# Re-timing of the small-projection thread, the pair marks and the transposed rope tables in the cooperative PE schedule

A Trainium2 kernel in Tile, reviewed for correctness before it was run.

## The reference

~~~python
import jax, jax.numpy as jnp
from jax import lax
import numpy as np
D_MODEL = 1024
BATCH = 1
SEQ = 512
DEPTH = 2
HEAD_DIM = 64
BLOCK_Q = 128
ROPE_THETA = 10000.0
EPS = 1e-6
N_BRANCH = 3
FOX_HEADS = 8
FOX_WIDTH = FOX_HEADS * HEAD_DIM
DSA_HEADS = 8
DSA_WIDTH = DSA_HEADS * HEAD_DIM
DSA_KV_RANK = 128
IDX_HEADS = 8
IDX_DIM = 64
DSA_TOPK_MAX = 256
SB_HEADS = 8
SB_WIDTH = SB_HEADS * HEAD_DIM
IN_SIZES = (FOX_WIDTH, FOX_WIDTH, FOX_WIDTH, FOX_HEADS, FOX_WIDTH,
            DSA_WIDTH, DSA_KV_RANK, IDX_HEADS * IDX_DIM, IDX_DIM, IDX_HEADS, DSA_WIDTH,
            SB_WIDTH, SB_WIDTH, SB_WIDTH, SB_WIDTH,
            N_BRANCH * D_MODEL)
N_IN = sum(IN_SIZES)
kernel_name = "hybrid_fox_dsa_stickbreak_gated_block"
def rms_norm(x, g):
    x32 = x.astype(jnp.float32)
    y = x32 * lax.rsqrt(jnp.mean(x32 * x32, axis=-1, keepdims=True) + EPS)
    return (y * g.astype(jnp.float32)).astype(x.dtype)
def rope(x, positions):
    half = x.shape[-1] // 2
    inv_freq = ROPE_THETA ** (-jnp.arange(half, dtype=jnp.float32) / half)
    ang = positions.astype(jnp.float32)[..., None] * inv_freq
    if x.ndim == 4:
        ang = ang[:, :, None, :]
    cos, sin = jnp.cos(ang), jnp.sin(ang)
    x32 = x.astype(jnp.float32)
    x1, x2 = x32[..., :half], x32[..., half:]
    return jnp.concatenate([x1 * cos - x2 * sin, x2 * cos + x1 * sin], axis=-1).astype(x.dtype)
def fox_attention(q, k, v, log_f):
    S, d = q.shape[1], q.shape[3]
    scale = d ** -0.5
    F = jnp.cumsum(log_f, axis=1).transpose(0, 2, 1)
    outs = []
    for i in range(S // BLOCK_Q):
        q0, q1 = i * BLOCK_Q, (i + 1) * BLOCK_Q
        s = jnp.einsum('bqhd,bkhd->bhqk', q[:, q0:q1], k[:, :q1]).astype(jnp.float32) * scale
        bias = F[:, :, q0:q1, None] - F[:, :, None, :q1]
        mask = jnp.arange(q0, q1)[:, None] >= jnp.arange(q1)[None, :]
        p = jax.nn.softmax(jnp.where(mask, s + bias, -jnp.inf), axis=-1)
        outs.append(jnp.einsum('bhqk,bkhd->bqhd', p.astype(v.dtype), v[:, :q1]))
    return jnp.concatenate(outs, axis=1)
def dsa_attention(q, k, v, iq, ik, iw, k_top):
    S, d = q.shape[1], q.shape[3]
    scale = d ** -0.5
    idx_scale = IDX_DIM ** -0.5
    gather = jax.vmap(lambda a, i: a[i])
    outs = []
    for i in range(S // BLOCK_Q):
        q0, q1 = i * BLOCK_Q, (i + 1) * BLOCK_Q
        kend = max(q1, k_top)
        qpos = jnp.arange(q0, q1)
        si = jnp.einsum('bqhd,bkd->bqhk', iq[:, q0:q1], ik[:, :kend]).astype(jnp.float32) * idx_scale
        score = jnp.einsum('bqhk,bqh->bqk', jax.nn.relu(si), iw[:, q0:q1].astype(jnp.float32))
        score = jnp.where(jnp.arange(kend)[None, None, :] <= qpos[None, :, None], score, -jnp.inf)
        _, sel = lax.top_k(score, k_top)
        valid = sel <= qpos[None, :, None]
        k_sel = gather(k, sel)
        v_sel = gather(v, sel)
        s = jnp.einsum('bqhd,bqkd->bqhk', q[:, q0:q1], k_sel).astype(jnp.float32) * scale
        p = jax.nn.softmax(jnp.where(valid[:, :, None, :], s, -jnp.inf), axis=-1)
        outs.append(jnp.einsum('bqhk,bqkd->bqhd', p.astype(v.dtype), v_sel))
    return jnp.concatenate(outs, axis=1)
def stick_breaking_attention(q, k, v):
    S, d = q.shape[1], q.shape[3]
    scale = d ** -0.5
    outs = []
    for i in range(S // BLOCK_Q):
        q0, q1 = i * BLOCK_Q, (i + 1) * BLOCK_Q
        z = jnp.einsum('bqhd,bkhd->bhqk', q[:, q0:q1], k[:, :q1]).astype(jnp.float32) * scale
        mask = jnp.arange(q0, q1)[:, None] > jnp.arange(q1)[None, :]
        log_1m = jnp.where(mask, jax.nn.log_sigmoid(-z), 0.0)
        between = lax.cumsum(log_1m, axis=3, reverse=True) - log_1m
        a = jnp.where(mask, jnp.exp(jax.nn.log_sigmoid(z) + between), 0.0)
        outs.append(jnp.einsum('bhqk,bkhd->bqhd', a.astype(v.dtype), v[:, :q1]))
    return jnp.concatenate(outs, axis=1)
def mixer_layer(x, c, positions, w_ada, b_ada, g_norm, w_in, b_fgt, g_kv, w_kv_up,
                w_br_fox, w_br_dsa, w_br_sb, w_out):
    B, S, _ = x.shape
    k_top = min(DSA_TOPK_MAX, S // 4)
    mod = jax.nn.silu(c) @ w_ada + b_ada
    shift, scale, gate = jnp.split(mod, 3, axis=-1)
    h = rms_norm(x, g_norm) * (1.0 + scale[:, None, :]) + shift[:, None, :]
    z = h @ w_in
    points = [int(p) for p in np.cumsum(IN_SIZES)[:-1]]
    (fq, fk, fv, ff, fg,
     dq, dckv, diq, dik, diw, dg,
     sq, sk, sv, sg, merge) = jnp.split(z, points, axis=-1)
    heads = lambda t, n: t.reshape(B, S, n, HEAD_DIM)
    log_f = jax.nn.log_sigmoid((ff + b_fgt).astype(jnp.float32))
    y_fox = fox_attention(heads(fq, FOX_HEADS), heads(fk, FOX_HEADS), heads(fv, FOX_HEADS), log_f)
    y_fox = y_fox.reshape(B, S, FOX_WIDTH) * jax.nn.silu(fg)
    kv = rms_norm(dckv, g_kv) @ w_kv_up
    dk, dv = kv[..., :HEAD_DIM], kv[..., HEAD_DIM:]
    q_d = rope(heads(dq, DSA_HEADS), positions)
    dk = rope(dk, positions)
    iq = rope(diq.reshape(B, S, IDX_HEADS, IDX_DIM), positions)
    ik = rope(dik, positions)
    iw = diw * (IDX_HEADS ** -0.5)
    y_dsa = dsa_attention(q_d, dk, dv, iq, ik, iw, k_top)
    y_dsa = y_dsa.reshape(B, S, DSA_WIDTH) * jax.nn.silu(dg)
    y_sb = stick_breaking_attention(heads(sq, SB_HEADS), heads(sk, SB_HEADS), heads(sv, SB_HEADS))
    y_sb = y_sb.reshape(B, S, SB_WIDTH) * jax.nn.silu(sg)
    m_fox, m_dsa, m_sb = jnp.split(jax.nn.sigmoid(merge), N_BRANCH, axis=-1)
    mixed = m_fox * (y_fox @ w_br_fox) + m_dsa * (y_dsa @ w_br_dsa) + m_sb * (y_sb @ w_br_sb)
    return x + gate[:, None, :] * (mixed @ w_out)
def setup_inputs(seed: int = 0) -> dict:
    key = jax.random.key(seed)
    ks = jax.random.split(key, 16)
    nrm = lambda k, shape, s: jax.random.normal(k, shape, jnp.float32) * s
    D = D_MODEL
    x = nrm(ks[0], (BATCH, SEQ, D), 1.0)
    c = nrm(ks[1], (BATCH, D), 1.0)
    offsets = jax.random.randint(ks[2], (BATCH, 1), 0, SEQ, dtype=jnp.int32)
    positions = jnp.arange(SEQ, dtype=jnp.int32)[None, :] + offsets
    return {
        "x": x,
        "c": c,
        "positions": positions,
        "w_ada": nrm(ks[3], (DEPTH, D, 3 * D), 0.5 * D ** -0.5),
        "b_ada": nrm(ks[4], (DEPTH, 3 * D), 0.02),
        "g_norm": 1.0 + nrm(ks[5], (DEPTH, D), 0.02),
        "w_in": nrm(ks[6], (DEPTH, D, N_IN), D ** -0.5),
        "b_fgt": 2.0 + nrm(ks[7], (DEPTH, FOX_HEADS), 0.5),
        "g_kv": 1.0 + nrm(ks[8], (DEPTH, DSA_KV_RANK), 0.02),
        "w_kv_up": nrm(ks[9], (DEPTH, DSA_KV_RANK, 2 * HEAD_DIM), DSA_KV_RANK ** -0.5),
        "w_br_fox": nrm(ks[10], (DEPTH, FOX_WIDTH, D), FOX_WIDTH ** -0.5),
        "w_br_dsa": nrm(ks[11], (DEPTH, DSA_WIDTH, D), DSA_WIDTH ** -0.5),
        "w_br_sb": nrm(ks[12], (DEPTH, SB_WIDTH, D), SB_WIDTH ** -0.5),
        "w_out": nrm(ks[13], (DEPTH, D, D), D ** -0.5),
        "g_final": 1.0 + nrm(ks[14], (D,), 0.02),
    }
def reference(x, c, positions, w_ada, b_ada, g_norm, w_in, b_fgt, g_kv, w_kv_up,
              w_br_fox, w_br_dsa, w_br_sb, w_out, g_final):
    for l in range(DEPTH):
        x = mixer_layer(x, c, positions, w_ada[l], b_ada[l], g_norm[l], w_in[l], b_fgt[l],
                        g_kv[l], w_kv_up[l], w_br_fox[l], w_br_dsa[l], w_br_sb[l], w_out[l])
    return rms_norm(x, g_final)
_drawn_inputs = setup_inputs
def setup_inputs(seed=0):
    import zlib
    import numpy as np
    out = dict(_drawn_inputs(seed))
    spreads = {}
    factors = {'b_ada': 4.034, 'g_norm': 8.0, 'b_fgt': 2.985, 'g_kv': 8.0, 'g_final': 2.876}
    for name, (base, spread) in spreads.items():
        noise = np.random.default_rng([zlib.crc32(name.encode()), seed]).standard_normal(out[name].shape)
        drawn = base * np.exp(spread * noise) if base else spread * noise
        out[name] = __import__('jax').numpy.asarray(drawn.astype(out[name].dtype))
    for name, factor in factors.items():
        out[name] = (out[name] * factor).astype(out[name].dtype)
    return out
~~~

## The kernel before

This version passed the check below.

Parts that the change does not touch are left out, as marked.

~~~python
from contextlib import ExitStack
from collections import deque
from itertools import chain
import numpy as np
import concourse.bass as bass
import concourse.tile as tile
from concourse import mybir
from concourse.masks import make_identity
from concourse._compat import with_exitstack
F32 = mybir.dt.float32
F32R = mybir.dt.float32r
I32 = mybir.dt.int32
AF = mybir.ActivationFunctionType
ALU = mybir.AluOpType
P = 128
D = 1024
S = 512
KC = D // P
NB = S // P
NH = 8
HD = 64
DEPTH = 2
EPS = 1e-6
BIG = 1.0e30
SENT = -2.0e38
NEG = -3.0e38
O_FQ, O_FK, O_FV, O_FF, O_FG = 0, 512, 1024, 1536, 1544
O_DQ, O_DCKV, O_DIQ, O_DIK, O_DG = 2056, 2568, 2696, 3208, 3280
O_SQ, O_SK, O_SV, O_SG, O_MERGE = 3792, 4304, 4816, 5328, 5840
NSM = 208
class Trunk:
    def __init__(self, ctx, tc, args):
# ... lines 33 to 35 left out
        self.sb = ctx.enter_context(tc.tile_pool(name="sb", bufs=1))
        self.pp = ctx.enter_context(tc.tile_pool(name="pp", bufs=1, space=bass.MemoryType.PSUM))
        self.dr = ctx.enter_context(tc.tile_pool(name="dr", bufs=1, space=bass.MemoryType.DRAM))
# ... lines 39 to 43 left out
    def t(self, shape, dt, tag, bufs=1):
        self.n += 1
        return self.sb.tile(shape, dt, tag=tag, name=f"{tag}_{self.n}", bufs=bufs)
    def ps(self, tag, shape=(P, 512)):
        self.n += 1
        bufs = {"g": 3, "t": 4, "a": 1}[tag]
        return self.pp.tile(list(shape), F32, tag="p" + tag, name=f"p{tag}_{self.n}", bufs=bufs)
# ... lines 51 to 53 left out
    def tp(self, o, i, n=P):
        self.now += 0.109
        self.nc.tensor.transpose(o, i, self.ident[:n, :n])
    def mark(self, key, us=0.0):
        self.ready[key] = self.now + us
    def has(self, *key):
        return lambda: self.ready.get(key, 1e9) <= self.now
    def spawn(self, gen, us=0.0):
        self.threads.append([self.now + us, gen])
    def poll(self):
# ... lines 64 to 245 left out
    def ada(self, l, part, out, gap):
        out[part] = m = self.t([P, 8], F32, f"mod{part}", 2)
        for b in range(4):
# ... lines 249 to 256 left out
            self.ada_end(l, part, b, 256, acc, m, "t")
        self.mark(("ada", l, part), 2.0)
    def rstd(self, out, ssq, n):
        nc = self.nc
# ... lines 261 to 303 left out
        for o in outs:
            nc.vector.tensor_tensor(o, t1, t2, ALU.add)
    def stack_q(self, qs, srcs, scale):
        half = (slice(0, 64), slice(64, 128))
        for i, (q, s) in enumerate(zip(qs, srcs)):
            a = half[i % 2]
            self.hi(q[a, :], s[a, :], scale)
        for i, (q, s) in enumerate(zip(qs, srcs)):
            a, b = half[i % 2], half[1 - i % 2]
            self.lo(q[b, :], s[a, :], q[a, :], scale)
    def stack_k(self, src, tags=(("kh", 5), ("kl", 5))):
        pt = self.ps("t")
        for tb in range(NB):
            self.tp(pt[:, tb * P:(tb + 1) * P], src[:, tb, :])
        kh, kl = [self.t([P, S], F32R, *x) for x in tags]
        self.hi(kh, pt)
        self.lo(kl, pt, kh)
        return kh, kl
    def small_raw(self, l, j):
        raw = self.t([P, 4, NSM], F32, "raw", 3)
        for dst, col, n in ((0, O_DCKV, 128), (128, O_DIK, 72), (200, O_FF, 8)):
            self.nc.sync.dma_start(raw[:, :, dst:dst + n],
                                   self.a["w_in"][l, j * 512:(j + 1) * 512, col:col + n].rearrange("(k p) n -> p k n", p=P))
        return raw
    def small_load(self, l, j):
        return self.split(self.small_raw(l, j))
    def small_take(self, sms, ps):
        sms.append(self.t([P, 2, NSM], F32, "tm", 2))
        self.nc.scalar.copy(sms[-1], ps[:, :2 * NSM].rearrange("p (t n) -> p t n", t=2))
    def small_post(self, l, sms):
        nc = self.nc
        wk = self.t([P, 1, P], F32, "y", 8)
        nc.sync.dma_start(wk[:, 0, :], self.a["w_kv_up"][l])
        wh = self.t([P, P], F32R, "pr0", 2)
        wl = self.t([P, P], F32R, "pr0", 2)
        self.hi(wh, wk[:, 0, :])
        self.lo(wl, wk[:, 0, :], wh)
        gkv = self.t([P, 256], F32, "ada")[:, :P]
        nc.sync.dma_start(gkv, self.a["g_kv"][l:l + 1, :].to_broadcast([P, P]))
        sm = [sms[tb // 2][:, tb % 2, :] for tb in range(NB)]
        ssq = self.t([P, NB], F32, "ssq", 2)
        for tb in range(NB):
            junk = self.t([P, P], F32, "rt1")
            self.pin(nc.scalar.activation(junk, sm[tb][:, 0:P], AF.Square, accum_out=ssq[:, tb:tb + 1]))
        r = self.t([P, NB], F32, "rstd", 2)
        self.rstd(r, ssq, P)
        kn = self.t([P, NB, P], F32, "tmp", 2)
        for tb in range(NB):
            nc.vector.scalar_tensor_tensor(kn[:, tb, :], sm[tb][:, 0:P], r[:, tb:tb + 1], gkv, ALU.mult, ALU.mult)
        ik = self.t([P, NB, P], F32, "tmp", 2)
        for u in range(2):
            v = ik[:, 2 * u:2 * u + 2, :]
            self.rope([v[:, :, 0:64], v[:, :, 64:128]], sms[u][:, :, 128:192],
                      self.C[:, 2 * u:2 * u + 2, :], self.Sg[:, 2 * u:2 * u + 2, :])
        iw = self.t([P, NB, NH], F32, "iw")
        for u in range(2):
            nc.vector.tensor_scalar(iw[:, 2 * u:2 * u + 2, :], sms[u][:, :, 192:200], float(NH ** -0.5), float(HD ** -0.5),
                                    ALU.mult, ALU.mult)
        self.iw = iw
        yield 8.0
        pt = self.ps("t")
        for tb in range(NB):
            self.tp(pt[:, tb * P:(tb + 1) * P], kn[:, tb, :])
        nh = self.t([P, S], F32R, "y", 8)
        nl = self.t([P, S], F32R, "y", 8)
        self.hi(nh, pt)
        self.lo(nl, pt, nh)
        pt = self.ps("t")
        for tb in range(NB):
            self.tp(pt[:NH, tb * P:(tb + 1) * P], sm[tb][:, 200:208])
        z = self.t([NH, S], F32, "fm", 2)
        w = self.t([NH, S], F32, "fm", 2)
        self.pin(nc.scalar.activation(z, pt[:NH, :], AF.Identity, bias=self.bf[l]))
        nc.scalar.activation(w, z, AF.Abs)
        nc.scalar.activation(w, w, AF.Sigmoid)
        nc.scalar.activation(w, w, AF.Ln)
        nc.vector.scalar_tensor_tensor(z, z, 0.0, w, ALU.min, ALU.add)
        nc.vector.tensor_tensor_scan(w, z, z, 0.0, ALU.add, ALU.bypass)
        self.frow = []
        for j in range(2):
            fr = self.t([P, S], F32, "mix", 8)
            nc.scalar.dma_start(fr[0:P:32, :], w[4 * j:4 * j + 4, :])
            self.frow.append(fr)
        yield 3.0
        self.ik = self.stack_k(ik, (("y", 8), ("y", 8)))
        self.mark(("ik", l), 3.0)
        ps = self.ps("a")
        for tb in range(NB):
            s = slice(tb * P, tb * P + P)
            for i, (x, y) in enumerate(((nh, wh), (nh, wl), (nl, wh))):
                self.mm(ps[:, s], x[:, s], y, i == 0, i == 2)
        kv = ps.rearrange("p (t c) -> p t c", t=NB)
        dv = self.t([P, NB, 192], F32R, "dvs")
        self.hi(dv[:, :, 0:64], kv[:, :, 64:128])
        self.hi(dv[:, :, 128:192], kv[:, :, 64:128])
        self.lo(dv[:, :, 64:128], kv[:, :, 64:128], dv[:, :, 0:64])
        self.dv = dv
        dk = self.t([P, NB, P], F32, "tmp", 2)
        self.rope([dk[:, :, 0:64], dk[:, :, 64:128]], kv[:, :, 0:64], self.C, self.Sg)
        yield 5.0
        yield from self.bank(3.0)
        self.dk = self.stack_k(dk)
    def turn_tables(self):
        self.CT, self.ST = [self.t([P, S], F32, n) for n in ("ropeCT", "ropeST")]
        for src, dst in ((self.C, self.CT), (self.Sg, self.ST)):
            pt = self.ps("t")
            both = self.t([P, NB, 2, HD], F32, "tmp", 2)
            self.nc.vector.tensor_copy(both, src.unsqueeze(2).to_broadcast([P, NB, 2, HD]))
            for tb in range(NB):
                self.tp(pt[:, tb * P:(tb + 1) * P], both[:, tb, :, :].rearrange("p a d -> p (a d)"))
            self.nc.vector.tensor_copy(dst, pt)
    def rope_pair(self, ps, ts, scale, qs):
        nc = self.nc
        n = ts.stop - ts.start
        ps = ps[:, ts]
        t1 = self.t([P, S], F32, "rq", 2)[:, :n]
        t2 = self.t([P, S], F32, "rq", 2)[:, :n]
        for j in range(4):
            nc.scalar.copy(t2[32 * j:32 * j + 32, :], ps[32 * (j ^ 1):32 * (j ^ 1) + 32, :])
        nc.vector.tensor_tensor(t1, ps, self.CT[:, ts], ALU.mult)
        nc.vector.tensor_tensor(t2, t2, self.ST[:, ts], ALU.mult)
        nc.vector.tensor_tensor(t1, t1, t2, ALU.add)
        q = [self.t([P, S], F32R, "qst", 6)[:, :n] for _ in range(2)]
        self.stack_q(q, (t1, t1), scale)
        qs += q
    def rope_q(self, l, col, ts, scale, qs, key, tag="g"):
        for j in range(2):
            w = self.a_unit(l, col + j * P)
            ps = self.ps("g" if j else tag)
            yield from self.gemm_a(ps, w, self.h(), range(KC), ts)
            self.rope_pair(ps, ts, scale, qs)
        self.mark(key, 8.0)
    def indexer(self, l, iqs):
        nc = self.nc
        self.score = [None] + [self.t([P, (b + 1) * P], F32, f"score{b}") for b in range(1, NB)]
        yield self.has("ik", l)
        kh, kl = self.ik
        for h in range(NH):
            if h % 4 == 0:
                yield self.has("iq", l, h // 4)
            q = iqs[h // 4][h % 4]
            for b in range(1, NB):
                n = (b + 1) * P
                yield from self.bank(T_HOLD)
                ps = self.ps("t")
                st = q[:, (b - 1) * P:b * P]
                self.mm(ps[:, :n], st, kh[:, :n], True, False)
                self.mm(ps[:, :n], st, kl[:, :n], False, True)
                r = self.t([P, 512], F32, "tmp", 2)
                nc.scalar.activation(r[:, :n], ps[:, :n], AF.Relu)
                s = self.score[b]
                w = self.iw[:, b, h:h + 1]
                if h == 0:
                    nc.vector.tensor_scalar(s, r[:, :n], w, None, ALU.mult)
                else:
                    nc.vector.scalar_tensor_tensor(s, r[:, :n], w, s, ALU.mult, ALU.add)
                yield IDX_GAP
            self.mark(("ix", l, h))
        for b in range(1, NB):
            d = self.score[b][:, b * P:(b + 1) * P]
            nc.gpsimd.affine_select(d, d, [[-1, P]], ALU.is_ge, NEG, base=0, channel_multiplier=1)
        yield from self.topk()
    def topk(self):
        nc = self.nc
        for b in range(1, NB):
            s = self.score[b]
            for _ in range(16):
                m8 = self.t([P, 8], F32, "m8", 2)
                self.pin(nc.vector.max(m8, s))
                nc.vector.match_replace(s, m8, s, SENT)
                yield TOPK_GAP
            nc.vector.tensor_scalar(s, s, SENT, BIG, ALU.not_equal, ALU.mult)
    def softmax_block(self, ps, bias, n, b, den):
        nc = self.nc
        p = self.t([P, n], F32, f"pr{b}", 1 + (b != 1))
        nm = self.t([P, 1], F32, "nm", 3)
        nc.vector.tensor_tensor_reduce(p, ps[:, :n], bias, 1.0, 3.0e38, ALU.add, ALU.min, nm)
        nc.scalar.activation(p, p, AF.Exp, bias=nm, scale=-1.0, accum_out=den)
        nc.vector.reciprocal(den, den)
        nc.scalar.activation(p, p, AF.Copy, scale=den)
        return p
    def fox_block(self, h, b, q, kh, kl, den):
        nc = self.nc
        n = (b + 1) * P
        part = 32 * (h % 4)
        fm = self.t([P, 512], F32, "fm", 2)
        nc.gpsimd.partition_broadcast(fm[:, :n], self.frow[h // 4][part:part + 1, :n])
        d = fm[:, b * P:n]
        nc.gpsimd.affine_select(d, d, [[-1, P]], ALU.is_ge, BIG, base=0, channel_multiplier=1)
        ps = self.ps("t")
        c = slice(b * P, n)
        self.mm(ps[:, :n], q[:, c], kh[:, :n], True, False)
        self.mm(ps[:, :n], q[:, c], kl[:, :n], False, True)
        return self.softmax_block(ps, fm[:, :n], n, b, den[:, b:b + 1])
# ... lines 498 to 506 left out
    def sb_block(self, b, q, kh, kl):
# ... lines 508 to 522 left out
        return s
    def head(self, l, kind, h, prev, y, block, vst, done):
        pr = []
        for b in range(NB):
# ... lines 527 to 530 left out
            yield QK_GAP
        self.mark(("qk", l, kind, h))
        yield SM_GAP if kind == "sb" else SM_GAP + 1.2
        yield lambda: not self.av_busy
        self.av_busy = True
        av = self.ps("a")
        th, tl = {}, {}
        for kb in range(NB + 1):
            if kb < NB:
                yield from self.bank(T_HOLD)
                n = (NB - kb) * P
                pt = self.ps("t")
                for qb in range(kb, NB):
                    self.tp(pt[:, (qb - kb) * P:(qb - kb + 1) * P], pr[qb][:, kb * P:(kb + 1) * P])
                th[kb] = self.t([P, 512], F32R, "pt", 4)
                tl[kb] = self.t([P, 512], F32R, "pt", 4)
                self.hi(th[kb][:, :n], pt[:, :n])
                self.lo(tl[kb][:, :n], pt[:, :n], th[kb][:, :n])
                if kb == 1:
                    self.mark(("t", l, kind, h))
            if kb:
                k = kb - 1
                n = (NB - k) * P
                self.mm(av[:, k * P:], vst(k), th[k][:, :n], k == 0, False)
                self.mm(av[:, k * P:], vst(k), tl[k][:, :n], False, k == NB - 1)
            if kb < NB:
                yield AV_GAP
        self.av_busy = False
        self.take_av(y, h % 2, av)
        if h % 2:
            self.spawn(done())
    def gate_tile(self, ps):
        nc = self.nc
        th = self.t([P, S], F32, "tmp", 2)
        nc.scalar.activation(th, ps, AF.Tanh, scale=0.5)
        g = self.t([P, S], F32, "gt", 2)
        nc.vector.scalar_tensor_tensor(g, th, 1.0, ps, ALU.add, ALU.mult)
        return g
    def take_av(self, y, o, av):
        nc = self.nc
        a = slice(64 * o, 64 * o + 64)
        b = slice(64 - 64 * o, 128 - 64 * o)
        nc.scalar.copy(y[a, :], av[b, :])
        nc.vector.tensor_tensor(y[a, :], y[a, :], av[a, :], ALU.add)
    def finish_pair(self, l, kind, p, gs, y, ys, wait):
        nc = self.nc
        yield lambda: p in gs
        g = gs[p]
        nc.vector.tensor_tensor(y, y, g, ALU.mult)
        if wait:
            yield wait
        yh = self.t([P, S], F32R, "y", 8)
        yl = self.t([P, S], F32R, "y", 8)
        self.hi(yh, y)
        self.lo(yl, y, yh)
        ys[p] = (yh, yl)
        self.mark((kind, l, "y", p), 4.0)
    def values(self, l, col, u, out, key):
        nc = self.nc
        out[u] = vs = self.t([P, NB, 4 * P], F32R, "vs", 2)
        def post(i, ps):
            pv = ps.rearrange("p (a b d) -> p a b d", a=4, b=2)
            dst = vs[:, 2 * i:2 * i + 2, :].rearrange("p t (a b d) -> p (t a) b d", a=2, b=4)
            self.hi(dst[:, :, 0::3, :], pv)
            self.lo(dst[:, :, 1:3, :], pv, dst[:, :, 0::3, :])
            if i:
                self.mark(key, 3.0)
        yield from self.b_gemm(l, col + u * 256, range(NB), post)
    def pair_q(self, ps, scale, q):
        q += [self.t([P, S], F32R, "qst", 6) for _ in range(2)]
        self.stack_q(q, (ps, ps), scale)
    def pair_k(self, ps, k):
        half = (slice(0, 64), slice(64, 128))
        for o in range(2):
            kh = self.t([P, S], F32R, "kh", 5)
            kl = self.t([P, S], F32R, "kl", 5)
            self.nc.gpsimd.memset(kl[half[1 - o], :].bitcast(F32), 0.0)
            k.append((kh, kl))
        for (kh, _), a in zip(k, half):
            self.hi(kh[a, :], ps[a, :])
        for (kh, kl), a in zip(k, half):
            self.lo(kl[a, :], ps[a, :], kh[a, :])
        for (kh, _), a, b in zip(k, half, half[::-1]):
            self.hi(kh[b, :], kh[a, :].bitcast(F32))
    def pair(self, l, kind, cols, p, scale, st):
        q, k = st[p] = ([], [])
        yield from self.a_gemm(l, cols[0] + p * P, lambda ps: self.pair_q(ps, scale, q))
        yield from self.a_gemm(l, cols[1] + p * P, lambda ps: self.pair_k(ps, k))
        self.mark((kind, l, "pair", p), 3.0)
    def silu(self, l, col, p, gs):
        def post(ps):
            gs[p] = self.gate_tile(ps)
        yield from self.a_gemm(l, col + p * P, post)
    def gate(self, l, b, m, th):
        yield from self.a_gemm(l, O_MERGE + b * D + m * P,
                               lambda ps: self.nc.scalar.activation(th, ps, AF.Tanh, scale=0.5))
    def merge(self, l, b, m, wname, ys, th, wb):
        nc = self.nc
        if m % 2 == 0:
            wb[:] = self.split(self.load(self.a[wname][l, :, m * P:m * P + 256], 4))
        py = self.ps("g")
        wh, wl = wb
        c = slice((m % 2) * P, (m % 2) * P + P)
        for k in range(4):
            self.mm3(py, wh[:, k, c], wl[:, k, c], ys[k][0], ys[k][1], k == 0, k == 3)
            yield
        nc.vector.scalar_tensor_tensor(th, th, 1.0, py, ALU.add, ALU.mult)
        if b:
            nc.vector.tensor_tensor(self.mix[m], self.mix[m], th, ALU.add)
    def project(self, l, gate, out, st):
        nc = self.nc
        last = l + 1 == DEPTH
        mH, mL = [], []
        for m in range(KC):
            mH.append(self.t([P, S], F32R, *(("kh", 5) if m < 5 else ("kl", 5))))
            mL.append(self.t([P, S], F32R, *(("qst", 6) if m < 6 else ("pt", 4))))
            self.hi(mH[m], self.mix[m])
            self.lo(mL[m], self.mix[m], mH[m])
        xc = st["xc"] = []
        acc = self.t([P, S], F32, "fm", 2)
        r = st["r"] = self.t([P, NB], F32, "rstd", 2)
        rows = [self.t([P, 2, D], F32, "vs", 2) for _ in range(2)] if last else None
        wu, pss, xrs = {}, {}, {}
        nh = 4
        def rest(m, ts):
            ps, xn = pss[m][:, ts], xc[m][:, ts]
            nc.vector.scalar_tensor_tensor(xn, ps, gate[:, m:m + 1], xrs[m][:, ts], ALU.mult, ALU.add)
            if m == 0:
                nc.scalar.activation(acc[:, ts], xn, AF.Square)
            else:
                sq = self.t([P, S], F32, "tm", 2)
                nc.scalar.activation(sq[:, ts], xn, AF.Square)
                nc.vector.tensor_tensor(acc[:, ts], acc[:, ts], sq[:, ts], ALU.add)
            if last:
                nc.scalar.activation(xn, xn, AF.Copy, scale=self.prm[:, 72 + m:73 + m])
                yield 2.0
                pt = self.ps("t")
                for tb in range(ts.start // P, ts.stop // P):
                    self.tp(pt[:, tb * P:(tb + 1) * P], xc[m][:, tb * P:(tb + 1) * P])
                for u in range(ts.start // 256, ts.stop // 256):
                    nc.scalar.copy(rows[u][:, :, m * P:(m + 1) * P],
                                   pt[:, u * 256:(u + 1) * 256].rearrange("p (t f) -> p t f", t=2))
            elif ts.stop == S:
                nc.scalar.dma_start(self.xd[m], xc[m])
            if m == KC - 1:
                yield 0.0 if last else 2.0 + 2.5 * (ts.start > 0)
                u = ts.start // 256
                sp = self.ps("a")
                for i in range(2):
                    c = ts.start + i * P
                    self.mm(sp[:, i:i + 1], acc[:, c:c + P], self.ones, True, True)
                self.rstd(r[:, 2 * u:2 * u + 2], sp[:, 0:2], D)
                if last:
                    for i in range(2):
                        o = rows[u][:, i, :]
                        tb = 2 * u + i
                        nc.vector.tensor_scalar(o, o, r[:, tb:tb + 1], None, ALU.mult)
                        nc.sync.dma_start(out[0, tb * P:(tb + 1) * P, :], o)
                else:
                    yield 2.5
                    rb = self.rows(r, "t", (2 * u, 2 * u + 1))
                    if u == 0:
                        self.new_h()
                    mod = st["mod"]
                    self.make_h(xc, rb, mod[1], mod[0], range(KC), slice(u * 256, u * 256 + 256))
                self.mark(("h", l + 1, u), 0.0)
        for half in (None, 0, 1):
            for m in (range(KC - nh) if half is None else range(KC - nh, KC)):
                ts = slice(0, S) if half is None else slice(half * 256, half * 256 + 256)
                if not half:
                    wu[m] = self.split(self.load(self.a["w_out"][l, :, m * P:(m + 1) * P], KC))
                    xrs[m] = self.t([P, S], F32, "yf", 4)
                    nc.scalar.dma_start(xrs[m], self.xd[m])
                    xc.append(self.t([P, S], F32, "mix", 8))
                    pss[m] = self.ps("t" if m > 4 and m % 2 else "g")
                yield from self.gemm_a(pss[m], wu[m], (mH, mL), range(KC), ts)
                self.spawn(rest(m, ts))
    def first_layer(self, fox, posts, mod):
        nc, xt = self.nc, self.xt
# ... lines 710 to 802 left out
            gw[b] = [self.t([P, 2, 256], F32R, "tm", 2), self.t([P, 2, 256], F32R, "pr3", 2)]
            self.hi(gw[b][0], raws["g", b])
            self.lo(gw[b][1], raws["g", b], gw[b][0])
        def chunks(b):
            for k in (2 * b, 2 * b + 1):
                nc.scalar.activation(self.hH[:, k, :], xn[k], AF.Identity, scale=mod[1][:, k:k + 1], bias=mod[0][:, k:k + 1])
                nc.vector.tensor_scalar(xn[k], xn[k], mod[1][:, k:k + 1], mod[0][:, k:k + 1], ALU.mult, ALU.add)
                self.lo(self.hL[:, k, :], xn[k], self.hH[:, k, :])
        pss = {u: self.ps("g") for u in range(3)}
        def unit(u, b):
            if b == 0 and u > 2:
                pss[u] = self.ps("t")
            ps = pss[u]
            for k in (2 * b, 2 * b + 1):
                if u < 4:
                    w = [x[:, k, :] for x in wt[u]]
                else:
                    w = [x[:, k - 2 * b, (u - 4) * P:(u - 3) * P] for x in gw[b]]
                self.mm3(ps, *w, h[0][k], h[1][k], k == 0, k == KC - 1)
        norm(0)
        ada_sums(0, lambda: (norm(1), split_single(0, 0)))
        chunks(0)
        split_single(1, 0)
        split_gates(0)
        split_single(2, 0)
        split_single(3, 0)
        norm(2)
        norm(3)
        for b in range(4):
            if b < 2:
                load_ada(b + 2)
                if b == 0:
                    for i in range(4):
                        load_single(i, 1)
                load_gates(b + 2)
            if b == 1:
                self.load_positions()
                self.forget_bias()
                for k in range(3):
                    nc.sync.dma_start(self.xd[k], xc[k])
            for u in (0, 1, 4, 5):
                unit(u, b)
            if b < 3:
                ada_sums(b + 1)
                chunks(b + 1)
                split_gates(b + 1)
                if b == 0:
                    for i in range(4):
                        split_single(i, 2)
                if b < 2:
                    norm(2 * b + 4)
                    norm(2 * b + 5)
            else:
                ws = [self.split(v) for v in small]
                self.mix[:3] = [self.t([P, S], F32, "mix", 8) for _ in range(3)]
                for m, u in enumerate((4, 5)):
                    nc.scalar.activation(self.mix[m], pss[u], AF.Tanh, scale=0.5)
            if b == 1:
                small = [self.small_raw(0, j) for j in range(2)]
            for u in (2, 3):
                unit(u, b)
        self.rope_tables()
        posts[0](pss[0])
        posts[1](pss[1])
        nc.scalar.activation(self.mix[2], pss[3], AF.Tanh, scale=0.5)
        posts[2](pss[2])
        return xc, ws
    def opening(self, l, fox, st, gs, xc, mod):
        q, k = st[0] = ([], [])
        sms = []
        def take_gate(ps):
            gs[0] = self.gate_tile(ps)
        post = (lambda ps: self.pair_q(ps, -0.125, q), lambda ps: self.pair_k(ps, k), take_gate)
        if l == 0:
            with self.tc.manual_schedule(engines={mybir.EngineType.DVE, mybir.EngineType.Activation, mybir.EngineType.Pool}):
                xc, ws = self.first_layer(fox, post, mod)
        h = self.h()
        sps = [self.ps("t") for _ in range(2)]
        if l == 0:
            for u in range(2):
                for kc in range(KC):
                    yield from self.gemm_b(sps[u], ws, NSM, (2 * u, 2 * u + 1), (kc,))
                self.small_take(sms, sps[u])
            self.spawn(self.small_post(l, sms), 2.0)
            self.spawn(self.spill(xc[3:], 3), 1.0)
            self.turn_tables()
            self.mark(("fox", l, "pair", 0), 0.0)
            return
        else:
            ws = [self.small_load(l, j) for j in range(2)]
            wu = [self.a_unit(l, c) for c in fox[:2]]
            pss = [self.ps("g") for _ in range(2)]
            for u in range(2):
                if u:
                    yield self.has("h", l, 1)
                ts = slice(u * 256, u * 256 + 256)
                for kc in range(KC):
                    yield from self.gemm_b(sps[u], ws, NSM, (2 * u, 2 * u + 1), (kc,))
                    for i in range(2):
                        yield from self.gemm_a(pss[i], wu[i], h, (kc,), ts)
                self.small_take(sms, sps[u])
                if u:
                    self.spawn(self.small_post(l, sms), 2.0)
                    for i in range(2):
                        post[i](pss[i])
            wu.append(self.a_unit(l, fox[2]))
            pss.append(self.ps("g"))
            yield from self.gemm_a(pss[2], wu[2], h)
        post[2](pss[2])
        self.mark(("fox", l, "pair", 0), 3.0)
    def attention(self, l, L):
        self.av_busy = False
        prev = None
        self.spawn(self.indexer(l, L["iq"]))
        for kind, scale, period in (("fox", -0.125, FOX_T), ("sb", 0.125, SB_T), ("dsa", -0.125, DSA_T)):
            st, gs, ys = L[kind]
            den = y = None
            for h in range(NH):
                p, o = h // 2, h % 2
                if kind == "dsa":
                    yield self.has("dq", l, h // 4)
                    q = L["dq"][h // 4][h % 4]
                    vst = lambda kb, o=o: self.dv[:, kb, 64 * o:64 * o + P]
                else:
                    yield self.has(kind, l, "pair", p)
                    yield self.has("v" + kind, l, h // 4)
                    q, k = st[p][0][o], st[p][1]
                    vst = lambda kb, h=h, vs=L["v" + kind]: vs[h // 4][:, kb, (h % 4) * P:(h % 4 + 1) * P]
                if o == 0:
                    y = self.t([P, S], F32, "yf", 4)
                    den = None if kind == "sb" else self.t([P, 2, NB], F32, "den", 2)
                if kind == "fox":
                    block = lambda b, h=h, q=q, k=k[o], d=den[:, o, :]: self.fox_block(h, b, q, *k, d)
                elif kind == "sb":
                    block = lambda b, q=q, k=k[o]: self.sb_block(b, q, *k)
                else:
                    block = lambda b, q=q, d=den[:, o, :]: self.dsa_block(b, q, d)
                wait = {"fox": None, "sb": self.has("merged", l, 0), "dsa": self.has("merged", l, 2)}[kind]
                done = lambda kind=kind, p=p, gs=gs, y=y, ys=ys, wait=wait: self.finish_pair(
                    l, kind, p, gs, y, ys, wait)
                self.spawn(self.head(l, kind, h, prev, y, block, vst, done))
                prev = (l, kind, h)
                yield period
    def later(self, l, mod, nxt):
        parts = [(l, 2, mod)] + ([(l + 1, 0, nxt), (l + 1, 1, nxt)] if l + 1 < DEPTH else [])
        for ll, part, out in parts:
            yield from self.ada(ll, part, out, 400.0 / (8 * len(parts)))
    def layer(self, l, xc, mod, nxt, out, carry):
        fox, sb = (O_FQ, O_FK, O_FG), (O_SQ, O_SK, O_SG)
        L = {k: ({}, {}, {}) for k in ("fox", "sb", "dsa")}
        L.update(iq=[[], []], dq=[[], []], vfox={}, vsb={})
        F, B, A = L["fox"], L["sb"], L["dsa"]
        self.mix = [None] * KC
        yield from self.opening(l, fox, F[0], F[1], xc, mod)
        self.spawn(self.attention(l, L))
        self.spawn(self.later(l, mod, nxt), 40.0)
        diq = lambda u: self.rope_q(l, O_DIQ + u * 256, slice(P, S), 1.0, L["iq"][u], ("iq", l, u), "g" if u else "t")
        dq = lambda u: self.rope_q(l, O_DQ + u * 256, slice(0, S), -0.125, L["dq"][u], ("dq", l, u))
        val = lambda kind, col, u: self.values(l, col, u, L["v" + kind], ("v" + kind, l, u))
        pair = lambda kind, cols, p, scale: self.pair(l, kind, cols, p, scale, L[kind][0])
        silu = lambda kind, col, p: self.silu(l, col, p, L[kind][1])
        def gate0(m):
            if self.mix[m]:
                return
            self.mix[m] = self.t([P, S], F32, "mix", 8)
            yield from self.gate(l, 0, m, self.mix[m])
        wb = [None, None]
        yield from diq(0)
        yield from val("fox", O_FV, 0)
        yield from diq(1)
        yield from val("fox", O_FV, 1)
        yield from gate0(0)
        for p in (1, 2, 3):
            yield from pair("fox", fox, p, -0.125)
            yield from silu("fox", O_FG, p)
            yield from gate0(2 * p - 1)
            if p < 3:
                yield from gate0(2 * p)
        yield from val("sb", O_SV, 0)
        yield from pair("sb", sb, 0, 0.125)
        yield from silu("sb", O_SG, 0)
        yield from pair("sb", sb, 1, 0.125)
        yield from silu("sb", O_SG, 1)
        yield from val("sb", O_SV, 1)
# ... lines 987 to 990 left out
        for m in range(KC):
            if m == 2:
                yield from pair("sb", sb, 2, 0.125)
                yield from silu("sb", O_SG, 2)
            if m == 6:
                yield from pair("sb", sb, 3, 0.125)
                yield from silu("sb", O_SG, 3)
            yield from self.merge(l, 0, m, "w_br_fox", F[2], self.mix[m], wb)
        self.mark(("merged", l, 0))
        yield self.has("qk", l, "sb", 5)
        yield from dq(0)
# ... lines 1002 to 1016 left out
        for m in range(KC):
# ... lines 1018 to 1028 left out
            yield from self.merge(l, 2, m, "w_br_sb", B[2], ths[m], wb)
        self.mark(("merged", l, 2))
        for m in range(G1, KC):
            yield from gate1(m)
# ... lines 1033 to 1051 left out
    def run(self, out):
        self.xd = self.dr.tile([KC, P, S], F32, name="xd")
# ... lines 1054 to 1058 left out
IDX_GAP, TOPK_GAP = 1.3, 4.0
QK_GAP, SM_GAP, AV_GAP, T_HOLD = 1.6, 2.0, 3.2, 4.0
# ... lines 1061 to 1064 left out
_INS = ["x", "c", "positions", "w_ada", "b_ada", "g_norm", "w_in", "b_fgt", "g_kv", "w_kv_up",
        "w_br_fox", "w_br_dsa", "w_br_sb", "w_out", "g_final"]
_OUTS = [((1, S, D), "float32")]
def kernel(**inputs):
# ... lines 1069 to 1075 left out
    for name in _INS:
        a = _np.ascontiguousarray(inputs[name])
        if a.dtype.kind in "iu":
            a = a.astype(_np.int64)
        arrays[f"in_{name}_dram"] = a
        args[name] = nc.dram_tensor(f"in_{name}_dram", a.shape, _mybir.dt.from_np(a.dtype), kind="ExternalInput").ap()
    outs = []
    for i, (shape, dtype) in enumerate(_OUTS):
        dt = _mybir.dt.from_np(_np.dtype(dtype))
        outs.append(nc.dram_tensor(f"out_{i}_dram", shape, dt, kind="ExternalOutput").ap())
# ... lines 1086 to 1091 left out
~~~

## The change

The change spaces out work that waits on DVE and ScalarE, so that the tensor engine's in-order stream does not stall on it. `turn_tables`, which builds the transposed cos/sin tables `CT` and `ST`, becomes a spawned generator. It issues each widening copy, yields 4 µs of modelled PE time, and only then takes a PSUM tile and transposes. The `ik` and `pair` marks move from 3 to 5 µs, and the pause before `dk` is stacked grows from 5 to 12 µs, so consumers are traced closer to the moment their operands are ready.

~~~diff
--- before.py
+++ after.py
@@ -385,9 +385,9 @@
             nc.scalar.dma_start(fr[0:P:32, :], w[4 * j:4 * j + 4, :])
             self.frow.append(fr)
         yield 3.0
         self.ik = self.stack_k(ik, (("y", 8), ("y", 8)))
-        self.mark(("ik", l), 3.0)
+        self.mark(("ik", l), 5.0)
         ps = self.ps("a")
         for tb in range(NB):
             s = slice(tb * P, tb * P + P)
             for i, (x, y) in enumerate(((nh, wh), (nh, wl), (nl, wh))):
@@ -399,17 +399,18 @@
         self.lo(dv[:, :, 64:128], kv[:, :, 64:128], dv[:, :, 0:64])
         self.dv = dv
         dk = self.t([P, NB, P], F32, "tmp", 2)
         self.rope([dk[:, :, 0:64], dk[:, :, 64:128]], kv[:, :, 0:64], self.C, self.Sg)
-        yield 5.0
+        yield 12.0
         yield from self.bank(3.0)
         self.dk = self.stack_k(dk)
     def turn_tables(self):
         self.CT, self.ST = [self.t([P, S], F32, n) for n in ("ropeCT", "ropeST")]
         for src, dst in ((self.C, self.CT), (self.Sg, self.ST)):
-            pt = self.ps("t")
             both = self.t([P, NB, 2, HD], F32, "tmp", 2)
             self.nc.vector.tensor_copy(both, src.unsqueeze(2).to_broadcast([P, NB, 2, HD]))
+            yield 4.0
+            pt = self.ps("t")
             for tb in range(NB):
                 self.tp(pt[:, tb * P:(tb + 1) * P], both[:, tb, :, :].rearrange("p a d -> p (a d)"))
             self.nc.vector.tensor_copy(dst, pt)
     def rope_pair(self, ps, ts, scale, qs):
@@ -615,9 +616,9 @@
     def pair(self, l, kind, cols, p, scale, st):
         q, k = st[p] = ([], [])
         yield from self.a_gemm(l, cols[0] + p * P, lambda ps: self.pair_q(ps, scale, q))
         yield from self.a_gemm(l, cols[1] + p * P, lambda ps: self.pair_k(ps, k))
-        self.mark((kind, l, "pair", p), 3.0)
+        self.mark((kind, l, "pair", p), 5.0)
     def silu(self, l, col, p, gs):
         def post(ps):
             gs[p] = self.gate_tile(ps)
         yield from self.a_gemm(l, col + p * P, post)
@@ -884,9 +885,9 @@
                     yield from self.gemm_b(sps[u], ws, NSM, (2 * u, 2 * u + 1), (kc,))
                 self.small_take(sms, sps[u])
             self.spawn(self.small_post(l, sms), 2.0)
             self.spawn(self.spill(xc[3:], 3), 1.0)
-            self.turn_tables()
+            self.spawn(self.turn_tables())
             self.mark(("fox", l, "pair", 0), 0.0)
             return
         else:
             ws = [self.small_load(l, j) for j in range(2)]
~~~

## The check

The check is the build for the chip, then a run in the instruction-level simulator with its race detector on. The run must end, and the outputs must be finite and agree with the reference within bounds. The ways it can end:

A. it passes
B. a data race: two accesses to the same memory (SBUF, PSUM or DRAM) that nothing orders, a PSUM bank conflict among them
C. a semaphore race: a wait that different increments can meet, or an increment or clear that is not ordered with a wait and can change what the wait sees
D. deadlock or hang: instructions wait on each other for ever, whether the build finds the cycle, the simulator stops, or the run times out
E. NaN or inf turns up in an output or on the way
F. wrong values: finite, but they differ from the reference by more than the check allows
G. a read of memory that was never written or still holds another tile's data, or an access out of bounds
H. the build refuses the kernel: no space, an operand or instruction that the hardware rules do not allow, or a check of the builder such as low-precision accumulation
I. the chip stops the program with an error

## The review, before the run

**Order of tracing, `CT` and `ST` (highest risk).** The writer is `self.nc.vector.tensor_copy(dst, pt)` in `turn_tables`. The readers are `self.CT[:, ts]` and `self.ST[:, ts]` in `rope_pair`. Tile derives dependencies from trace order, so each write must be traced before its read.

Formerly the inline call guaranteed that. Now `self.spawn(self.turn_tables())` only queues a thread. `rope_q` has no `has(...)` guard, and no mark is set when the tables are finished.

Let T0 be `self.now` at the spawn.
- The first poll runs the first step: both tiles are created, `both` is copied, and `yield 4.0` follows.
- `CT` is therefore written at T0+4.0 or later.
- The second trip yields 4.0 again, so `ST` is written no earlier than about T0+8.4, after four transposes at 0.109.

Meanwhile `layer` goes straight to `diq(0)`. For j=0 it issues 8 chunks of 3 matmuls over 384 columns. The body of `mm` is hidden. At one column per cycle at 2.4 GHz (the Trainium skill, "TensorE: Matmul & The Clock Gate"), a matmul costs about 0.16 µs and the GEMM about 3.9 µs. The three-term hi/lo split suggests F32R runs at that rate.

No other thread adds PE time before then.
- `small_post` has no PE work until after its `yield 8.0`.
- `indexer` waits for `ik`.
- Heads wait for `vfox`.

So the first `rope_pair` is traced near T0+3.9, before either table is written. Even at twice the assumed cost, 7.7 µs, `ST` is still unwritten. At the 2.4 GHz rate the j=1 `rope_pair`, near T0+8.2, also precedes the `ST` write. The reads have no earlier writer, and the later copies merely become WAR successors.

**Slots of `tmp` (2) against PSUM tag `t`.** The new code order of first writes in `tmp` is:
- `both1`, about T0+0.5
- `kn` and `ik`, about T0+2.4, from `small_post`
- `both2`, about T0+5.3

`ik` takes the slot of `both1`. `both2` must then wait for `kn` or `ik` to be released. `kn` is released by its transposes into a `t` bank, traced after `yield 8.0`, at about T0+10.4. The second table's `pt` is traced earlier, at about T0+9.5.

Since tiles of one tag are first written in code order, the `kn` bank waits for the second table's bank. That bank waits for `both2`, which waits for `kn`. This is a cycle. It would be a slot deadlock at build if the earlier read is not rejected first. Before the change, both `both` tiles were finished before `small_post` began.

**Checked and found safe.**
- `("ik", l)` at 5.0 and `pair` at 5.0: each mark still follows the tracing of its producer, so later readers only move later.
- `yield 12.0` before `stack_k(dk)`: the first reader of `self.dk` is in the dsa heads, long after fox and sb. `dk` holds a `tmp` slot longer, which leaves one for the indexer's `r`.
- `take_gate` has its `tmp` use traced before the spawn.
- `self.C` and `self.Sg` are written in `first_layer` by `rope_tables()`, before the thread starts.
- Shapes and layout of the transposes are unchanged. `pt` is fully written by four 128-column blocks before its copy.
- Semaphores are all generated by Tile, and no manual increments are touched. Bank access within each tile is ordered by its dependencies.
- Numerics are unchanged when the tables hold data.
- Layer 1 reuses the finished tables. Only layer 0's first `diq` is exposed.

**Least trusted place.** `self.spawn(self.turn_tables())` together with the unguarded `self.CT` / `self.ST` reads in `rope_pair`. A `has("tables")` wait would close the read hazard. Taking both `both` tiles ahead of `kn` would remove the cycle. The main uncertainty is which is reported first: the read of an unwritten tile, or the slot cycle.

Chances: A 4%, B 1%, C 0%, D 33%, E 6%, F 2%, G 46%, H 7%, I 1%.

Forecast: G.

## The result

The version deadlocked.

~~~text
DeadlockException: Deadlock detected!
Tile tmp_185_922 (needed by I-923, InstTensorCopy from kernel.py::410) is waiting for a slot of tag 'tmp' of pool 'sb' (bufs=2); all of that tag's slots are held by tmp_169_857, tmp_170_862.
Tile wh_261_1318 (needed by I-1320, InstActivation from kernel.py::94) is waiting for a slot of tag 'wh' of pool 'sb' (bufs=4); all of that tag's slots are held by wh_192_961, wh_195_967, wh_219_1148, wh_237_1222.
Tile raw_328_1636 (needed by I-1637, InstDMACopy from kernel.py::104) is waiting for a slot of tag 'raw' of pool 'sb' (bufs=3); all of that tag's slots are held by raw_260_1316, raw_263_1322, raw_308_1556.
If the tiles on a line above must be live at the same time, raise bufs= for their tag or give some of them another tag.
  line 1087, in kernel: with _tile.TileContext(nc, schedule_with_timeline_sim=True) as tc:
~~~

## The repair

A later version passed the same check. Against the failing version:

~~~diff
--- before.py
+++ after.py
@@ -380,44 +380,41 @@
         nc.vector.scalar_tensor_tensor(z, z, 0.0, w, ALU.min, ALU.add)
         nc.vector.tensor_tensor_scan(w, z, z, 0.0, ALU.add, ALU.bypass)
         self.frow = []
         for j in range(2):
             fr = self.t([P, S], F32, "mix", 8)
             nc.scalar.dma_start(fr[0:P:32, :], w[4 * j:4 * j + 4, :])
             self.frow.append(fr)
         yield 3.0
         self.ik = self.stack_k(ik, (("y", 8), ("y", 8)))
-        self.mark(("ik", l), 5.0)
+        self.mark(("ik", l), 8.0)
         ps = self.ps("a")
         for tb in range(NB):
             s = slice(tb * P, tb * P + P)
             for i, (x, y) in enumerate(((nh, wh), (nh, wl), (nl, wh))):
                 self.mm(ps[:, s], x[:, s], y, i == 0, i == 2)
         kv = ps.rearrange("p (t c) -> p t c", t=NB)
         dv = self.t([P, NB, 192], F32R, "dvs")
         self.hi(dv[:, :, 0:64], kv[:, :, 64:128])
         self.hi(dv[:, :, 128:192], kv[:, :, 64:128])
         self.lo(dv[:, :, 64:128], kv[:, :, 64:128], dv[:, :, 0:64])
         self.dv = dv
         dk = self.t([P, NB, P], F32, "tmp", 2)
         self.rope([dk[:, :, 0:64], dk[:, :, 64:128]], kv[:, :, 0:64], self.C, self.Sg)
-        yield 12.0
+        yield 25.0
         yield from self.bank(3.0)
         self.dk = self.stack_k(dk)
     def turn_tables(self):
         self.CT, self.ST = [self.t([P, S], F32, n) for n in ("ropeCT", "ropeST")]
-        for src, dst in ((self.C, self.CT), (self.Sg, self.ST)):
-            both = self.t([P, NB, 2, HD], F32, "tmp", 2)
-            self.nc.vector.tensor_copy(both, src.unsqueeze(2).to_broadcast([P, NB, 2, HD]))
-            yield 4.0
+        for src, dst in zip(self.both, (self.CT, self.ST)):
             pt = self.ps("t")
             for tb in range(NB):
-                self.tp(pt[:, tb * P:(tb + 1) * P], both[:, tb, :, :].rearrange("p a d -> p (a d)"))
+                self.tp(pt[:, tb * P:(tb + 1) * P], src[:, tb, :, :].rearrange("p a d -> p (a d)"))
             self.nc.vector.tensor_copy(dst, pt)
     def rope_pair(self, ps, ts, scale, qs):
         nc = self.nc
         n = ts.stop - ts.start
         ps = ps[:, ts]
         t1 = self.t([P, S], F32, "rq", 2)[:, :n]
         t2 = self.t([P, S], F32, "rq", 2)[:, :n]
         for j in range(4):
             nc.scalar.copy(t2[32 * j:32 * j + 32, :], ps[32 * (j ^ 1):32 * (j ^ 1) + 32, :])
@@ -857,18 +854,22 @@
                 ws = [self.split(v) for v in small]
                 self.mix[:3] = [self.t([P, S], F32, "mix", 8) for _ in range(3)]
                 for m, u in enumerate((4, 5)):
                     nc.scalar.activation(self.mix[m], pss[u], AF.Tanh, scale=0.5)
             if b == 1:
                 small = [self.small_raw(0, j) for j in range(2)]
             for u in (2, 3):
                 unit(u, b)
         self.rope_tables()
+        self.both = []
+        for src in (self.C, self.Sg):
+            self.both.append(self.t([P, NB, 2, HD], F32, "yf", 4))
+            nc.vector.tensor_copy(self.both[-1], src.unsqueeze(2).to_broadcast([P, NB, 2, HD]))
         posts[0](pss[0])
         posts[1](pss[1])
         nc.scalar.activation(self.mix[2], pss[3], AF.Tanh, scale=0.5)
         posts[2](pss[2])
         return xc, ws
     def opening(self, l, fox, st, gs, xc, mod):
         q, k = st[0] = ([], [])
         sms = []
         def take_gate(ps):
@@ -878,21 +879,21 @@
             with self.tc.manual_schedule(engines={mybir.EngineType.DVE, mybir.EngineType.Activation, mybir.EngineType.Pool}):
                 xc, ws = self.first_layer(fox, post, mod)
         h = self.h()
         sps = [self.ps("t") for _ in range(2)]
         if l == 0:
             for u in range(2):
                 for kc in range(KC):
                     yield from self.gemm_b(sps[u], ws, NSM, (2 * u, 2 * u + 1), (kc,))
                 self.small_take(sms, sps[u])
+            self.turn_tables()
             self.spawn(self.small_post(l, sms), 2.0)
             self.spawn(self.spill(xc[3:], 3), 1.0)
-            self.spawn(self.turn_tables())
             self.mark(("fox", l, "pair", 0), 0.0)
             return
         else:
             ws = [self.small_load(l, j) for j in range(2)]
             wu = [self.a_unit(l, c) for c in fox[:2]]
             pss = [self.ps("g") for _ in range(2)]
             for u in range(2):
                 if u:
                     yield self.has("h", l, 1)
~~~

## Which parts matter

Each of these was run through the same check:

- only the part of the repair at lines 389 to 389 (from `self.mark(("ik", l), 5.0)`) of the failing version: deadlocked, as before
- only the part of the repair at lines 403 to 403 (from `yield 12.0`) of the failing version: deadlocked, as before
- only the part of the repair at lines 866 to 866 (from `posts[0](pss[0])`) of the failing version: deadlocked, as before
- the repair without its part at lines 389 to 389 (from `self.mark(("ik", l), 5.0)`) of the failing version: passed the check
- the repair without its part at lines 403 to 403 (from `yield 12.0`) of the failing version: passed the check

## Why

**What waits.** Counted from the printed line 403, line 410 is the widening copy in `turn_tables`, `self.nc.vector.tensor_copy(both, ...)`. Tile `tmp_185_922` is therefore a `both` tile. Its number shows that it belongs to the second of the two trips, since the first trip's `both` is created before `small_post` starts.

**What holds.** `tmp_169_857` and `tmp_170_862` have consecutive tile counts, and their trailing numbers leave room for exactly four instructions between them. That fits `kn` and `ik` in `small_post`: `kn` is created, four `scalar_tensor_tensor` calls fill it, and `ik` is created with no other tile between. By these numbers both holders come before the waiter in traced order.

**The cycle.**
- `both` waits for `kn` or `ik` to be released.
- `kn` is released by its four transposes into `pt = self.ps("t")`, traced only after `yield 8.0`. `ik` is released later still, in `stack_k(ik, ...)`, after `yield 3.0`.
- The transposes of `both` also write a `self.ps("t")` tile, traced after `yield 4.0`.
- Tiles of one tag are first written in code order. If the `both` bank is traced before the `kn` bank, the `kn` bank cannot be written first.
- So `kn` waits for the `both` bank, that bank waits for `both`, and `both` waits for `kn`.

The yields give that order. Take T0 as the spawn. `small_post` starts at T0+2.0, so the `kn` bank comes at T0+10 or later. With prompt polling, the second trip's bank comes near T0+8.4: two waits of 4.0 plus four transposes at 0.109. The body of `poll` is left out, so these times are estimates.

Before the change, the inline call traced both copies and all eight transposes before `small_post` ran.

**The other two message lines.** `raw_260` directly precedes `wh_261` in the numbering, so the `raw` wait probably follows from the blocked `wh` split. Why the four `wh` tiles are held is not shown. GEMMs stalled behind the transposes of `both` in the tensor engine's in-order stream would fit.

**The repair.** Three connected pieces remove the fault:
- the copies move into `first_layer`, in tag `yf` with 4 slots;
- `turn_tables` loses its yields and reads `self.both`;
- `self.turn_tables()` is called inline before `small_post` is spawned.

The `both` tiles then no longer compete for `tmp`, and their banks precede the `kn` bank. This cures the cycle rather than silencing the check. It also fixes the trace order of the table writes before every `rope_pair` read.

**What the runs decide.**
- Raising line 389 (`ik` mark to 8.0) or line 403 (`yield 25.0`) does not cure it. Each alone still deadlocked, and the repair passed when either one was left out; leaving out both at once was not run.
- The `first_layer` copies alone deadlocked, because `turn_tables` still made its own `tmp` tiles.
- The `pair` mark at 5.0 stays in the passing version, so it does not cause the deadlock by itself.

The rewritten `turn_tables` and the inline call were not tried separately. The version before the change passed with an inline call and `tmp` tiles, so restoring that call and body alone would probably suffice (not run with the new delays).

**Not settled.** The message prints no `pt` line. That the `kn` bank is held by tag order is inferred; the missing line only shows that no full PSUM tag was reported. Whether a `rope_pair` also read `CT` or `ST` before they were written was never reported.

## On a chip

No program reaches the chip: the traceback ends at `with _tile.TileContext(nc, schedule_with_timeline_sim=True) as tc:`, so the slot cycle stops the build itself. Whether the table reads would have come too early on a chip is not shown by any run.

## The review in hindsight

The review named the cause and then chose another letter. It wrote "`both2` must then wait for `kn` or `ik` to be released", which matches the holders in the message, and it closed the loop through the PSUM tag `t`. It gave D 33% and forecast G at 46%.

The step that went wrong is "It would be a slot deadlock at build if the earlier read is not rejected first." Nothing printed shows a check that rejects an unwritten read during tracing. The check is stated as the build first and the simulator run after it, and a slot deadlock is found in the build. If the read is found only in the run, the build fault comes first.

The read hazard also rested on a guess. The body of `mm` is left out, and the rate of about 0.16 µs per matmul was assumed. The cycle rested mostly on printed numbers, apart from prompt polling by the hidden `poll`: `yield 8.0` in `small_post`, `yield 4.0` in `turn_tables`, the 2.0 of the spawn and the two `tmp` slots. Its detail that `ik` takes the slot of the first `both` is not shown, but the cycle does not depend on it.

## What to carry to other kernels

When inline code becomes a delayed thread, list every tag it shares with threads that run in its gap. For each shared tag, compare the order of first writes with the order in which the other tag's slots are released. Here a two-slot SBUF tag and a PSUM tag were taken in opposite orders by two threads. Raising two delays in another thread, each alone, did not help. When two faults seem about equally likely, forecast the one found at the earlier stage of the check.
